# A change to a kernel

A Trainium2 kernel in raw Bass. Each change is traced through the code before it is run; then its result is given, and at the end why.

## The inputs

From the reference program:

~~~python
D_MODEL = 1024
BATCH = 1
SEQ = 1024
DEPTH = 1
DEC_BATCH = 1
DEC_SEQ = 32
PAST_LEN = 1024
CHUNK = 64
D_MIX = D_MODEL
GDN_WIDTH = D_MIX // 2
GDN_HEAD_DIM = 128
GDN_HEADS = GDN_WIDTH // GDN_HEAD_DIM
CONV_W = 4
QKV_A = 3 * GDN_WIDTH
DIFF_WIDTH = D_MIX - GDN_WIDTH
DIFF_HEAD_DIM = 64
DIFF_HEADS = DIFF_WIDTH // (2 * DIFF_HEAD_DIM)
DIFF_V_DIM = 2 * DIFF_HEAD_DIM
Q_BLOCK = 128
N_BUCKETS = 32
REL_MAX_DIST = 128
PEER_HEADS = 8
N_KEYS = 128
N_EXPERTS = N_KEYS * N_KEYS
PEER_D_KEY = 256
PEER_HALF = PEER_D_KEY // 2
PEER_TOPK = 16
PEER_BLOCK = 256
EPS = 1e-6
F32 = jnp.float32
OFF_Z = QKV_A
OFF_A = OFF_Z + GDN_WIDTH
OFF_B = OFF_A + GDN_HEADS
OFF_QB = OFF_B + GDN_HEADS
OFF_KB = OFF_QB + DIFF_WIDTH
OFF_VB = OFF_KB + DIFF_WIDTH
IN_COLS = OFF_VB + DIFF_WIDTH
kernel_name = 'hybrid_gdn_diffattn_peer_stream'
~~~

The reference program's inputs, by name, type and shape:

~~~text
x_prompt: float32 [1, 1024, 1024]
x_sample: float32 [1, 32, 1024]
c_prompt: float32 [1, 1024]
c_sample: float32 [1, 1024]
cache_k: float32 [1, 1, 1024, 4, 128]
cache_v: float32 [1, 1, 1024, 4, 128]
state_gdn: float32 [1, 1, 4, 128, 128]
state_conv: float32 [1, 1, 3, 1536]
w_ada: float32 [1, 1024, 6144]
b_ada: float32 [1, 6144]
norm1: float32 [1, 1024]
norm2: float32 [1, 1024]
w_in: float32 [1, 1024, 3592]
conv_w: float32 [1, 4, 1536]
a_log: float32 [1, 4]
dt_bias: float32 [1, 4]
gdn_onorm: float32 [1, 128]
lam_q1: float32 [1, 64]
lam_k1: float32 [1, 64]
lam_q2: float32 [1, 64]
lam_k2: float32 [1, 64]
diff_subln: float32 [1, 128]
w_out: float32 [1, 1024, 1024]
peer_wq: float32 [1, 1024, 2048]
peer_keys: float32 [1, 8, 2, 128, 128]
peer_u: float32 [1, 16384, 1024]
peer_v: float32 [1, 16384, 1024]
rel_table: float32 [32, 4]
final_norm: float32 [1024]
~~~

## The kernel

This version passes the check below. Parts that the changes do not touch are left out, as marked.

~~~python
import math
from collections import Counter
from contextlib import ExitStack
import numpy as np
import concourse.bass as bass
from concourse import mybir
FP32 = mybir.dt.float32
U32 = mybir.dt.uint32
ACT = mybir.ActivationFunctionType
ALU = mybir.AluOpType
AX = mybir.AxisListType
P = 128
D = 1024
DC = D // P
SEQ = 1024
NT = SEQ // P
NTILES = NT + 1
LS = 32
# ... lines 19 to 31 left out
PH = 8
TOPK = 16
PAIRS = 80
NSLOT = PH * TOPK
# ... lines 36 to 40 left out
def before(t, unit=1):
# ... lines 42 to 83 left out
def condition(nc, g, d):
    with ExitStack() as ctx, Memory(nc, ctx) as m:
        GC = 512
        NG = 2 * D // GC
# ... lines 88 to 91 left out
        xs = m.sb("xs", [P, D])
        sq = m.sb("sq", [P, D])
# ... lines 94 to 108 left out
        PS = g["PS"]
        block = m.block()
        @block.sync
        def _(sp):
            row = 0
            for name in ("c_prompt", "c_sample", "b_ada", "norm1"):
                rows = d[name][0, 0:2 * D if name == "b_ada" else D].rearrange("(k p) -> k p", p=P)
# ... lines 116 to 127 left out
        def _(act):
            xr = d["x_prompt"][0].rearrange("(t p) c -> p t c", p=P)
            act.wait_ge(zeroed, 1)
            act.dma_start(xs[0:LS, :], d["x_sample"][0]).then_inc(ld_sample, 16)
# ... lines 132 to 157 left out
        def _(pool):
# ... lines 159 to 163 left out
            pool.affine_select(out=g["rowmask"][:, :], in_=g["ones"][:, 0:1], compare_op=ALU.is_ge, fill=0.0, base=LS - 1,
# ... lines 165 to 189 left out
        def _(dve):
# ... lines 191 to 194 left out
            dve.tensor_scalar(ms[:, :], ms[:, :], 1.0 / D, EPS, ALU.mult, ALU.add).then_inc(mean_done, 1)
# ... lines 196 to 207 left out
class Modulation:
    GC = 512
    ROW = {2: G1, 3: B2, 4: S2, 5: G2}
    def __init__(self, g, d, m, groups, bufs, banks):
# ... lines 212 to 215 left out
        if self.scaled:
            self.n2 = m.sb("mod_n2", [2, D])
# ... lines 218 to 223 left out
        row = self.d["b_ada"][0, first * self.GC:(first + count) * self.GC].partition_broadcast(2)
# ... lines 225 to 238 left out
        last = pe.matmul(self.g["PS"][0:2, self.banks[i % len(self.banks)], :], self.g["cS"][:, :, k], self.bufs[i % len(self.bufs)][:, k, :],
                         start=(k == 0), stop=(k == DC - 1))
# ... lines 241 to 243 left out
        n, at = self.groups[i], self.out[:, i, :]
# ... lines 245 to 247 left out
        sums = dve.tensor_tensor(at, self.g["PS"][0:2, self.banks[i % len(self.banks)], :], self.bias[:, i, :], ALU.add)
# ... lines 249 to 258 left out
def project(nc, g, d):
    with ExitStack() as ctx, Memory(nc, ctx) as m:
        xt = g["xt"]
        xn = m.sb("xn", [P, D])
# ... lines 263 to 275 left out
        PS = g["PS"]
# ... lines 277 to 324 left out
        def _(act):
            for n in ("xn_ready", "group_sbuf", "z_silu", "conv_silu", "squares", "root"):
                act.sem_inc(s[n], 1)
            def normalise(t):
                act.wait_ge(dma["x_loaded"], now(t, 16))
                act.wait_ge(s["hT_psum"], before(t))
                act.activation(xn[:, :], xt[:, :], ACT.Copy, scale=g["rstd1"][:, bass.ds(t, 1)]).then_inc(s["xn_ready"], 1)
# ... lines 332 to 453 left out
def deltanet(nc, g, d):
    with ExitStack() as ctx, Memory(nc, ctx) as m:
# ... lines 456 to 489 left out
        S = m.sb("S", [P, H, P])
# ... lines 491 to 502 left out
        PS = g["PS"]
        ident, ones = g["ident"], g["ones"]
# ... lines 505 to 512 left out
        def bank(b, w=H * P):
# ... lines 514 to 516 left out
        def row(x, n=H):
# ... lines 518 to 610 left out
        def _(act):
# ... lines 612 to 616 left out
            act.activation(sp1[:, :, :], sp1[:, :, :], ACT.Exp, scale=-1.0).then_inc(act_gates, 1)
# ... lines 618 to 784 left out
        def _(dve):
# ... lines 786 to 810 left out
            def body(i, p, levels, state, rows):
                t, b, q = i + 1, i - 1, 1 - p
                def level(l):
                    if not levels:
                        return
                    for a in range(PAIRS):
                        if l == 0:
# ... lines 818 to 820 left out
                            continue
# ... lines 822 to 898 left out
SLOTS = [NSLOT] * NT + [NSLOT // 4]
RING = 7
DIAGS = 4
# ... lines 902 to 906 left out
EVERY = ((PROJECT_AT, DELTA_AT, 4, (0, 1, 2)), (DELTA_AT, ATTEND_AT, 4, (0,)), (ATTEND_AT, NSLOT * FRONT, 3, (0,)))
class Between:
    def __init__(self, emit, count, lag=0):
        self.emit, self.count, self.lag, self.at = emit, count, lag, 0
# ... lines 911 to 927 left out
def group(t):
    return int(t == NT)
def number(t, n):
    return t * NSLOT + n
def on_dve(c):
    return 3 * LAG < c % NSLOT < NSLOT - 1 and any(a <= c < b and c % few in some for a, b, few, some in EVERY)
class Attention:
    QKB, YB, TB, KB = 7, 6, (4, 5), (2, 3)
    KW = [P * (t + 1) for t in range(NT)] + [PAST + LS]
    def __init__(self, nc, g, d, m, t0, t1, wout, V, base, step, pace=1.0):
        self.g, self.d, self.pace = g, d, pace
        self.t0, self.t1, self.n = t0, t1, (t1 - t0) * H
        self.wout = m.sb("wout", [P, DC, D]) if wout is None else wout
        self.V = m.sb("V", [P, NTILES, 512]) if V is None else V
        self.base, self.step = base, step
        self.KT = m.sb("KT", [P, H, min(t1, NT) * P + (LS if t1 > NT else 0)])
# ... lines 944 to 951 left out
        self.sc = m.sb("sc", [P, 3, min(t1, NT) * P + (LS if t1 > NT else 0)])
# ... lines 953 to 959 left out
        self.xs = m.sb("xs", [P, 2, LS])
# ... lines 961 to 965 left out
        self.x1 = m.sb("x1", [P, D])
        self.g1 = m.sb("g1", [P, D])
# ... lines 968 to 977 left out
    def at(self, n, off=0):
# ... lines 979 to 1012 left out
    def sync(self, sp, more=()):
        g, d, s, t0 = self.g, self.d, self.s, self.t0
        rest = g["rest"]
        tiles = range(self.t1 - t0)
# ... lines 1017 to 1029 left out
        def residual():
            for tl in tiles:
# ... lines 1032 to 1034 left out
                else:
                    sp.dma_start(self.x1[0:LS, :], d["x_sample"][0]).then_inc(s["x_in"], 16)
                if tl == 0 or t == NT:
                    sp.dma_start(self.g1[:, :], g["modrows"][group(t), G1].partition_broadcast(P)).then_inc(s["g1_in"], 16)
# ... lines 1039 to 1063 left out
    def scalar(self, act):
        s, n_heads = self.s, self.n
        PS, KT, qz, sc, aT, mT = self.g["PS"], self.KT, self.qz, self.sc, self.aT, self.mT
# ... lines 1067 to 1080 left out
        def keys_queries():
            for n in range(n_heads):
                yield self.at(n, -6)
                t, h = self.tile(n), n % H
                kw = P if t < NT else LS
# ... lines 1086 to 1104 left out
        def transposed():
            for n in range(n_heads):
                for r, blocks in enumerate(self.rounds(n)):
# ... lines 1108 to 1112 left out
                    if blocks[0] == NT:
                        act.activation(aT[0:LS, NT, :], bank[0:LS, 0:P], ACT.Copy).then_inc(s["t_sb"], 1)
# ... lines 1115 to 1138 left out
        def extra():
            for n in range(n_heads):
                if self.tile(n) == NT:
# ... lines 1142 to 1144 left out
                    act.activation(self.xs[:, :, :], PS[:, self.TB[(fills[0] - 1) % 2], 0:2 * LS].rearrange("p (j c) -> p j c", j=2),
                                   ACT.Copy).then_inc(s["t_sb"], 1)
        return [start(), keys(), keys_queries(), extra(), exponentials(), transposed(), norms(), mixed()]
    def tensor(self, pe):
        g, s, n_heads = self.g, self.s, self.n
        PS, ident, KT, qz, sc, aT, mT = g["PS"], g["ident"], self.KT, self.qz, self.sc, self.aT, self.mT
        SK = PS[:, :, :].rearrange("p b c -> p (b c)")
# ... lines 1152 to 1180 left out
        def scores():
            for n in range(n_heads):
                t, h = self.tile(n), n % H
                K = self.KW[t]
                for j in range(2):
# ... lines 1186 to 1190 left out
                    for c in range(0, min(K, 1024), 512):
                        cw = min(512, K - c)
                        a = self.score_at(n, j, c)
                        last = pe.matmul(SK[:, a:a + cw], qz[:, j, :], KT[:, h, c:c + cw], start=True, stop=True)
                    last.then_inc(s["scores"], 1)
                    if t == NT and j == 0:
                        bank = next_bank()
                        for i in range(2):
                            last = pe.matmul(bank[:, i * LS:(i + 1) * LS], qz[:, i, :], KT[:, h, PAST:PAST + LS], start=True, stop=True)
                        last.then_inc(s["t_psum"], 1)
                        of_extra[n] = fills[0]
        def transposes():
            for n in range(n_heads):
                for r, blocks in enumerate(self.rounds(n)):
# ... lines 1205 to 1209 left out
                    for k, b in enumerate(blocks):
                        if b == NT:
                            last = pe.transpose(bank[0:LS, 0:P], a[:, PAST:PAST + LS], ident[:, :])
# ... lines 1213 to 1260 left out
    def vector(self, dve):
        g, s, n_heads = self.g, self.s, self.n
        PS, sc, ls, inv = g["PS"], self.sc, self.ls, self.inv
        SK = PS[:, :, :].rearrange("p b c -> p (b c)")
# ... lines 1265 to 1276 left out
        def scores():
            for n in range(n_heads):
# ... lines 1279 to 1282 left out
                for j in range(2):
# ... lines 1284 to 1292 left out
                    if far:
                        dve.tensor_scalar(row[:, 0:far], SK[:, a:a + far], SCALE, self.cfar[:, h:h + 1], ALU.mult, ALU.add)
                    if t == NT:
                        dve.wait_ge(s["t_sb"], self.of_extra[n])
                        dve.scalar_tensor_tensor(row[:, PAST:PAST + LS], self.xs[:, j, :], SCALE, self.bias[:, h, P:P + LS], ALU.mult, ALU.add)
                    b0 = 0 if t else P
                    dve.scalar_tensor_tensor(row[:, far:far + near], SK[:, a + far:a + far + near], SCALE,
# ... lines 1300 to 1304 left out
                dve.tensor_reduce(self.mx[:, n % 2, :], sc[:, first:first + 2, 0:K], AX.X, ALU.max, negate=True).then_inc(s["max_ready"], 1)
# ... lines 1306 to 1364 left out
class Router:
    @staticmethod
    def sems(m):
        names = ("x1_in square mean root rstd h2a h2b h2_ready stored hT_psum hT_sb q_psum q_sb sc_psum sc_sb m1 i1 r1 m2 i2 cand "
                 "c1 ci1 cr1 c2 ci2 eighth single middle shifts pair first split places fi oh1 oh2 e_sum idx_ready gsub gexp gsum ginv gate_ready key_in key_ps key_sb rows")
# ... lines 1370 to 1372 left out
    def __init__(self, nc, g, d, m, stage, routes, banks=((2, 3), (4, 5), (2, 3)), streamed=False):
# ... lines 1374 to 1380 left out
        self.h2r = m.sb("h2r", [P, D])
# ... lines 1382 to 1389 left out
        self.ab = m.sb("abi", [P, 2, NSLOT], U32)
        self.abf = m.sb("abf", [P, 2, NSLOT])
        self.ef = m.sb("ef", [P, 2, NSLOT])
        self.ssr = m.sb("ssr", [P, 1])
        self.gs = m.sb("gs", [P, PH])
        self.rows = m.sb("rows", [P, 2, D])
# ... lines 1396 to 1409 left out
        at = self.wq[:, b % 2, :, :] if self.streamed else self.wq[:, :, b * 512:(b + 1) * 512]
        sp.dma_start(at, wv[:, :, b * 512:(b + 1) * 512]).then_inc(self.r[f"wq{b}"], 16)
    def sync_of_one(self, sp, stored, first, free):
        r, (rt, w0, w1) = self.r, self.routes[0]
        def at(p):
            return w0 + p * (w1 - w0) / NSLOT
# ... lines 1416 to 1437 left out
    def sync(self, sp):
        g, r = self.g, self.r
        for rt in self.routed:
# ... lines 1441 to 1447 left out
            if group(rt):
# ... lines 1449 to 1462 left out
    def route_scalar(self, act, rt, w0, w1):
        r, q, PS = self.r, rt, self.g["PS"]
        SK = PS[:, :, :].rearrange("p b c -> p (b c)")
        def at(p):
            return w0 + p * (w1 - w0) / NSLOT
# ... lines 1468 to 1482 left out
        act.activation(self.h2r[:, :], self.h2r[:, :], ACT.Copy, scale=self.ssr[:, 0:1]).then_inc(r["h2a"], 1)
        yield at(19)
        act.wait_ge(r["hT_psum"], q + 1)
        act.activation(self.h2T[:, :, :], SK[:, self.HBANK[0] * 512:(self.HBANK[1] + 1) * 512].rearrange("p (k c) -> p k c", c=P), ACT.Copy).then_inc(r["hT_sb"], 1)
# ... lines 1487 to 1500 left out
    def route_tensor(self, pe, rt, w0, w1):
        r, q, PS, ident = self.r, rt, self.g["PS"], self.g["ident"]
        SK = PS[:, :, :].rearrange("p b c -> p (b c)")
        def at(p):
            return w0 + p * (w1 - w0) / NSLOT
# ... lines 1506 to 1518 left out
        for c in range(DC):
            last = pe.transpose(SK[:, (self.HBANK[0] * 4 + c) * P:(self.HBANK[0] * 4 + c + 1) * P], self.h2r[:, c * P:(c + 1) * P], ident[:, :])
# ... lines 1521 to 1550 left out
    def route_vector(self, dve, rt, w0, w1):
        r, q, g = self.r, rt, self.g
        PS, sc, v, ix, ixf, tv, ti = g["PS"], self.sc, self.v, self.ix, self.ixf, self.tv, self.ti
# ... lines 1554 to 1558 left out
        def at(p):
            return w0 + p * (w1 - w0) / NSLOT
        yield at(4)
        dve.wait_ge(r["square"], q + 1)
        dve.tensor_scalar(self.ssr[:, :], self.ssr[:, :], 1.0 / D, EPS, ALU.mult, ALU.add).then_inc(r["mean"], 1)
# ... lines 1564 to 1568 left out
        dve.wait_ge(r["rows"], 16 * (1 + self.stage + group(rt)))
# ... lines 1570 to 1663 left out
        dve.tensor_copy(ixf[:, :, :], ix[:, :, :]).then_inc(r["fi"], 1)
# ... lines 1665 to 1668 left out
        dve.wait_ge(r["fi"], q + 1)
        iv = ixf[:, :, :].rearrange("p (h two) k -> p h two k", two=2)
        for j in range(2):
            if j:
                dve.wait_ge(r["e_sum"], 2 * q + 1)
            dve.tensor_tensor(c3, bc(g["iota"][:, :].unsqueeze(1), [P, NSLOT, TOPK]), bc(self.abf[:, j, :].unsqueeze(2), [P, NSLOT, TOPK]),
# ... lines 1675 to 1680 left out
            dve.tensor_reduce(self.ef[:, j, :], c3, AX.X, ALU.add).then_inc(r["e_sum"], 1)
# ... lines 1682 to 1686 left out
        dve.tensor_reduce(self.gs[:, :], gt, AX.X, ALU.add).then_inc(r["gsum"], 1)
# ... lines 1688 to 1697 left out
class Experts:
    HBANK = 6
    def __init__(self, nc, g, d, m):
        self.g, self.d = g, d
        self.steps = [(t, 0, SLOTS[t]) for t in range(NTILES)] + [(None, 0, 0)]
        self.r = g["route"]
        names = "h2_psum taken scaled x2 square mean root rstd yn yw fold1 folded dotted gelu coef diag v_used summed x1e_in fin_in g2_in packed"
# ... lines 1705 to 1707 left out
        self.uv_in = [m.sem(f"e_uv_in{j}") for j in range(RING)]
# ... lines 1709 to 1712 left out
    def h2_loads(self, t):
        return sum(64 if group(u) else 16 for u in range(t % 2, t + 1, 2) if not from_router(u))
# ... lines 1715 to 1722 left out
    def pool(self, pool):
# ... lines 1724 to 1726 left out
        def g2_row(t):
            pool.dma_start(g["g2"][:, :], g["modrows"][group(t), G2].partition_broadcast(P)).then_inc(f["g2_in"], 16)
        def start_tile(t):
# ... lines 1730 to 1732 left out
            if t >= 2:
                pool.wait_ge(f["dotted"], number(t - 2, SLOTS[t - 2]))
            if not group(t):
                pool.dma_start(g["h2e"][:, t % 2, :], g["h2_scratch"][t]).then_inc(self.h2_in[t % 2], 16)
                return
            k = SLOTS[NT]
            for q in range(4):
                pool.dma_start(g["h2e"][q * LS:(q + 1) * LS, t % 2, :], g["h2_scratch"][t, 0:LS]).then_inc(self.h2_in[t % 2], 16)
            pool.wait_ge(r["idx_ready"], t + 1)
            pool.wait_ge(r["gate_ready"], t + 1)
            for q in range(4):
                pool.dma_start(g["idx_s"][q * LS:(q + 1) * LS, :], idx[0:LS, t % HELD, q * k:(q + 1) * k]).then_inc(f["packed"], 16)
                pool.dma_start(g["gate_s"][q * LS:(q + 1) * LS, :], gate[0:LS, t % HELD, q * k:(q + 1) * k]).then_inc(f["packed"], 16)
        def gather(c):
            t, n = (NT, c - number(NT, 0)) if c >= number(NT, 0) else divmod(c, NSLOT)
            if n == 0 and group(t):
                pool.wait_ge(f["packed"], 16 * 8)
            elif n == 0:
                pool.wait_ge(r["idx_ready"], t + 1)
            at = g["idx_s"][:, n:n + 1] if group(t) else idx[:, t % HELD, n:n + 1]
            self.v_free(pool, c - RING)
            pool.indirect_dma_start(out=g["uvbuf"][:, c % RING, :], out_offset=None, in_=d["peer_uv"],
                                    in_offset=bass.IndirectOffsetOnAxis(ap=at, axis=0)).then_inc(self.uv_in[c % RING], 16)
        def tiles():
            yield -1
            g2_row(0)
            start_tile(0)
            for t in range(1, NTILES):
                yield number(t, 0 if group(t) else -16)
                start_tile(t)
        def finish():
            for t in range(NTILES):
                end = number(t, SLOTS[t])
                yield end + 4
                some(pool, self.y_out, 16 * t)
                pool.dma_start(g["ye"][:, :], g["x1_scratch"][t]).then_inc(f["x1e_in"], 16)
                if t == 0:
                    yield end + 15
                    pool.dma_start(g["fnorm"][:, :], d["final_norm"].partition_broadcast(P)).then_inc(f["fin_in"], 16)
                if t == NT - 1:
                    yield end + 20
                    pool.wait_ge(f["x2"], t + 1)
                    g2_row(NT)
                yield end + 40
                pool.wait_ge(f["yw"], t + 1)
                if group(t):
                    pool.dma_start(d["y_s"][0], g["ye"][0:LS, :]).then_inc(self.y_out, 16)
                else:
                    pool.dma_start(yv[t], g["ye"][:, :]).then_inc(self.y_out, 16)
        slots = Between(gather, number(NT, SLOTS[NT]))
        weave(slots, tiles(), finish())
        slots.rest()
        pool.wait_ge(self.y_out, 16 * NTILES)
    def row(self, turn, parts=(), lag=0):
        emits, woven, at = [], list(parts), 0
        def shifted(part, by):
            for p in part:
                yield p + by
        for k, (t, lo, hi) in enumerate(self.steps):
            slot, flush, more = turn(k)
            emits += [(slot, n, flush if n == hi - lo - 1 else None) for n in range(hi - lo)]
            woven += [shifted(x, at) for x in more]
            at += hi - lo
        def emit(n):
            slot, n, flush = emits[n]
            slot(n)
            if flush:
                flush()
        slots = Between(emit, at, lag)
        weave(slots, *woven)
        slots.rest()
    def scalar(self, act, k):
        t, lo, hi = self.steps[k]
        f, g, fi = self.f, self.g, k - 1
        def diagonal(n):
            c = number(t, lo + n)
            of = slice(lo + n, lo + n + 1)
            by = g["gate_s"][:, of] if group(t) else g["gate"][:, t % HELD, of]
            act.wait_ge(f["dotted"], c + 1)
            act.activation(g["acts"][:, of], g["dots"][:, of], ACT.Gelu).then_inc(f["gelu"], 1)
            act.wait_ge(f["gelu"], c + 1)
            act.activation(g["coef"][:, of], g["acts"][:, of], ACT.Copy, scale=by).then_inc(f["coef"], 1)
            if not on_dve(c):
# ... lines 1816 to 1822 stand in the diff
                if from_router(t):
                    act.wait_ge(self.r["h2_ready"], t + 1)
                    rows = self.router.h2r[:, :]
                else:
                    act.wait_ge(self.h2_in[t % 2], self.h2_loads(t))
                    rows = g["h2e"][:, t % 2, :]
                act.activation(g["PS"][:, self.HBANK:self.HBANK + 2, :].rearrange("p b c -> p (b c)"), rows, ACT.Copy).then_inc(f["h2_psum"], 1)
            if n == 0 and group(t):
                act.wait_ge(f["packed"], 16 * 8)
            elif n == 0:
                act.wait_ge(self.r["gate_ready"], t + 1)
            diagonal(n)
        def finish():
            yield 8
            act.wait_ge(f["x2"], fi + 1)
            act.activation(g["yacc"][:, :], g["ye"][:, :], ACT.Square, accum_out=g["sse"][:, :]).then_inc(f["square"], 1)
            yield 12
            act.wait_ge(f["mean"], fi + 1)
            act.activation(g["sse"][:, :], g["sse"][:, :], ACT.Sqrt).then_inc(f["root"], 1)
            yield 17
            act.wait_ge(f["rstd"], fi + 1)
            act.activation(g["ye"][:, :], g["ye"][:, :], ACT.Copy, scale=g["sse"][:, 0:1]).then_inc(f["yn"], 1)
        return slot, None, [finish()] if k else []
    def tensor(self, pe, k):
        t, lo, hi = self.steps[k]
        f, g, PS = self.f, self.g, self.g["PS"]
        def weighted(n):
            n = lo + n
            c = number(t, n)
            if on_dve(c):
                return
            at = self.on_pe(c)
            pe.wait_ge(f["diag"], at)
            pe.wait_ge(self.uv_in[c % RING], 16 * (c // RING + 1))
# ... lines 1857 to 1862 stand in the diff
        return weighted, None, []
    def vector(self, dve, k):
        t, lo, hi = self.steps[k]
        f, g, fi = self.f, self.g, k - 1
        PS = g["PS"]
        SK = PS[:, :, :].rearrange("p b c -> p (b c)")
        def weighted(n):
            c = number(t, n)
            dve.wait_ge(f["coef"], c + 1)
            dve.wait_ge(self.uv_in[c % RING], 16 * (c // RING + 1))
            some(dve, f["summed"], self.on_dve(c) - 1)
            rows, by = g["uvbuf"][:, c % RING, D:2 * D], g["coef"][:, n:n + 1]
            if any(on_dve(number(t, x)) for x in range(n)):
                dve.scalar_tensor_tensor(g["yacc"][:, :], rows, by, g["yacc"][:, :], ALU.mult, ALU.add).then_inc(f["summed"], 1)
            else:
                some(dve, f["square"], t)
                dve.tensor_scalar(g["yacc"][:, :], rows, by, None, ALU.mult).then_inc(f["summed"], 1)
        def slot(n):
            if n == 0:
                if not from_router(t):
                    dve.wait_ge(self.h2_in[t % 2], self.h2_loads(t))
                if in_psum(t):
                    dve.wait_ge(f["h2_psum"], self.in_psum_to(t))
            c = number(t, lo + n)
            h2 = SK[:, self.HBANK * 512:self.HBANK * 512 + D] if in_psum(t) else g["h2e"][:, t % 2, :]
            dve.wait_ge(self.uv_in[c % RING], 16 * (c // RING + 1))
            dve.scalar_tensor_tensor(g["uvbuf"][:, c % RING, 0:D], g["uvbuf"][:, c % RING, 0:D], 1.0, h2, ALU.mult, ALU.mult,
                                     accum_out=g["dots"][:, lo + n:lo + n + 1]).then_inc(f["dotted"], 1)
            if n >= BEHIND and on_dve(c - BEHIND):
                weighted(lo + n - BEHIND)
        def flush():
            for n in range(hi - BEHIND, hi):
                if on_dve(number(t, n)):
                    weighted(n)
        def finish():
            y, acc, end = g["ye"][:, :], g["yacc"][:, :], number(fi, SLOTS[fi] - 1)
            yield LAG + 0.5
            some(dve, f["square"], fi)
# ... lines 1901 to 1907 stand in the diff
                some(dve, f["summed"], self.on_dve(end))
                dve.tensor_tensor(acc, SK[:, 0:D], acc, ALU.add).then_inc(f["taken"], 1)
                yield LAG + 1.5
                dve.wait_ge(f["taken"], fi + 1)
                dve.tensor_tensor(acc, acc, g["g2"][:, :], ALU.mult).then_inc(f["scaled"], 1)
                dve.wait_ge(f["scaled"], sum(any(on_dve(number(u, n)) for n in range(SLOTS[u])) for u in range(fi + 1)))
            else:
                dve.tensor_tensor(acc, SK[:, 0:D], g["g2"][:, :], ALU.mult).then_inc(f["taken"], 1)
            yield LAG + 2.5
            dve.wait_ge(f["taken"], fi + 1)
            dve.wait_ge(f["x1e_in"], 16 * (fi + 1))
            dve.tensor_tensor(y, y, acc, ALU.add).then_inc(f["x2"], 1)
            yield 12
            dve.wait_ge(f["square"], fi + 1)
            dve.tensor_scalar(g["sse"][:, :], g["sse"][:, :], 1.0 / D, EPS, ALU.mult, ALU.add).then_inc(f["mean"], 1)
            yield 16
            dve.wait_ge(f["root"], fi + 1)
            dve.reciprocal(g["sse"][:, :], g["sse"][:, :]).then_inc(f["rstd"], 1)
            yield 21
            dve.wait_ge(f["fin_in"], 16)
            dve.wait_ge(f["yn"], fi + 1)
            dve.tensor_tensor(y, y, g["fnorm"][:, :], ALU.mult).then_inc(f["yw"], 1)
        return slot, flush, [finish()] if k else []
    def folding(self, dve):
        f, g = self.f, self.g
        dve.tensor_reduce(g["fold_s"][:, :], g["ident"][:, :].rearrange("p (r c) -> p c r", r=4), AX.X, ALU.add).then_inc(f["fold1"], 1)
        dve.wait_ge(f["fold1"], 1)
        dve.tensor_copy(g["fold"][:, :].rearrange("p (r c) -> p r c", r=4), bc(g["fold_s"][:, :].unsqueeze(1), [P, 4, LS])).then_inc(f["fold1"], 1)
    def folded(self, pe):
# ... lines 1937 to 1943 stand in the diff
    BLOCKS, GROUPS, ZED, TAIL, SAMPLE = 12, 3, 3, 4, 8
    TAPS = 2 * (CONV_W - 1) * 12
    def __init__(self, nc, g, d, m, t0, base, steps, kept):
        self.g, self.d, self.t0, self.n = g, d, t0, NTILES - t0
        n = self.n
        self.rows, self.z, self.ab = kept
        self.units = [(b // 4, b) for b in range(self.BLOCKS)] + [(self.ZED, i) for i in range(n)]
        self.units += [(self.SAMPLE, c) for c in range(3)] + [(self.TAIL, 0)] + [(c, i) for c in (5, 6, 7) for i in range(n)]
        self.base, self.steps = base, steps
        self.long = (n - 1) * P
        self.cols = self.long + LS
        self.half = self.cols // 2
        self.wide = self.cols + 2 * (CONV_W - 1)
        self.xt = self.rows[:, :, :, :, :].rearrange("p t j h c -> p t (j h c)")[:, :, 0:D]
        self.hT = m.sb("hT", [P, DC, n * P])
        self.w = m.sb("wst", [P, 2, DC, 512])
        self.wab = m.sb("wab", [P, DC, 8])
        self.st = m.sb("st", [P, 3, 512])
        self.small = m.sb("taps_rows", [self.TAPS + CONV_W * 12, P])
        self.taps = m.sb("taps", [P, self.TAPS + CONV_W * 12])
        self.yT = m.sb("yT", [P, 3, self.wide])
        self.acc = m.sb("accT", [P, 2, self.wide - 3])
        self.cT = m.sb("cT2", [P, 2, self.long])
        self.cS = m.sb("cS2", [P, self.BLOCKS, LS])
        self.tails = m.sb("tails", [P, 2, CONV_W - 1, 12])
        self.ends = self.small[0:self.TAPS, :]
        self.ss = m.sb("ssp", [P, 2, n - 1])
        self.rs = m.sb("rsp", [P, 2, n - 1])
        self.sqs = self.acc[0:LS, :, 0:H * P].rearrange("p c (h x) -> p c h x", h=H) if self.wide > H * P else m.sb("sqs", [LS, 2, H, P])
        self.sss = m.sb("sss", [LS, 2, H])
        self.rss = m.sb("rss", [LS, 2, H])
        names = ("zeroed small_in taps_psum taps_sb normal hT_psum hT_sb y_psum y_sb tapped sum silu t_psum squares mean root rstd normed v_rows "
                 "s_squares s_mean s_root s_rstd wab_in ends_psum ends_sb out_stored")
        self.s = {x: m.sem("q_" + x) for x in names.split()}
        self.w_in = [m.sem(f"q_w_in{j}") for j in range(2)]
        self.x_in = [m.sem(f"q_x_in{i}") for i in range(n)]
        self.kept = [m.sem(f"q_kept{j}") for j in range(3)]
    def at(self, k, off=0):
        return self.base + min(k, self.BLOCKS) * self.steps[0] + max(0, k - self.BLOCKS) * self.steps[1] + off
    def half_step(self, k):
        return self.steps[k >= self.BLOCKS] / 2
    def columns(self, c):
        return c * 512 if c < self.TAIL else QKV + RQ + (c - 5) * 512
    def stored(self, k):
        return max(0, k - self.units.index((5, 0)) + 1)
    def bank(self, k):
        return self.g["PS"][:, self.YB[k % 2][0], :]
    def sync(self, sp):
        g, d, s, t0, n = self.g, self.d, self.s, self.t0, self.n
        groups = [0, 1, 2, 3, 5, 6, 7]
        wv = d["w_in"][0].rearrange("(k p) c -> p k c", p=P)
        half = self.TAPS // 2
        def weights(j):
            a = self.columns(groups[j])
            sp.dma_start(self.w[:, j % 2, :, :], wv[:, :, a:a + 512]).then_inc(self.w_in[j % 2], 16)
        def streams():
            yield -1
            sp.dma_start(self.small[0:half, :], g["pre"][t0 * P:t0 * P + 3, :].rearrange("j (b c) -> (j b) c", c=P)).then_inc(s["small_in"], 16)
            sp.dma_start(self.small[half:2 * half, :], d["state_conv"][0, 0].rearrange("j (b c) -> (j b) c", c=P)).then_inc(s["small_in"], 16)
            sp.dma_start(self.small[2 * half:, :], d["conv_w"][0].rearrange("j (b c) -> (j b) c", c=P)).then_inc(s["small_in"], 16)
            for i in range(n - 1):
                sp.dma_start(self.xt[:, i, :], d["x_prompt"][0, (t0 + i) * P:(t0 + i + 1) * P, :]).then_inc(self.x_in[i], 16)
            weights(0)
            sp.wait_ge(s["zeroed"], 1)
            sp.dma_start(self.xt[0:LS, n - 1, :], d["x_sample"][0]).then_inc(self.x_in[n - 1], 16)
            yield self.at(0, 1)
            sp.wait_ge(s["hT_psum"], n)
            weights(1)
            sp.dma_start(self.wab[:, :, :], wv[:, :, QKV + RA:QKV + RQ]).then_inc(s["wab_in"], 16)
            for j in range(2, len(groups)):
                k = max(x for x, (c, _) in enumerate(self.units) if c == groups[j - 2])
                yield self.at(k, self.half_step(k) + 0.3)
                sp.wait_ge(s["y_psum"], k + 1)
                weights(j)
        def kept():
            for k, (c, i) in enumerate(self.units):
                if self.TAIL < c < self.SAMPLE:
                    yield self.at(k, self.half_step(k) + 1.7)
                    sp.wait_ge(s["y_sb"], k + 1)
                    j, a = self.stored(k) - 1, self.columns(c) - QKV
# ... lines 2024 to 2037 left out
    def scalar(self, act):
        g, s, n = self.g, self.s, self.n
        PS, long, half = g["PS"], self.long, self.half
        halos = self.taps[:, 0:self.TAPS].rearrange("p (s j b) -> p s j b", s=2, j=3)
        def normal():
            for i in range(n):
# ... lines 2044 to 2046 left out
                act.activation(self.xt[:, i, :], self.xt[:, i, :], ACT.Copy, scale=g["rstd1"][:, t:t + 1]).then_inc(s["normal"], 1)
        def products():
            for k, (c, i) in enumerate(self.units):
                if c == self.SAMPLE:
                    yield from sample(k, i)
                    continue
# ... lines 2053 to 2055 left out
                if c < self.GROUPS:
# ... lines 2057 to 2062 left out
                    act.activation(yT[:, 6 + long:6 + long + LS], y2[:, long - half:half], ACT.Copy)
# ... lines 2064 to 2075 left out
        def sample(k, c):
# ... lines 2077 to 2079 left out
            if c == 2:
                act.activation(self.rows[0:LS, n - 1, c, :, :], bank[0:LS, :].rearrange("p (h c) -> p h c", h=H), ACT.Copy).then_inc(s["y_sb"], 1)
                return
            for h in range(H):
                last = act.activation(self.sqs[:, c, h, :], bank[0:LS, h * P:(h + 1) * P], ACT.Square, accum_out=self.sss[:, c, h:h + 1])
# ... lines 2085 to 2087 left out
            act.activation(self.rss[:, c, :], self.sss[:, c, :], ACT.Sqrt, scale=float(P) if c == 0 else 1.0).then_inc(s["s_root"], 1)
            yield self.at(k, 3.4)
            act.wait_ge(s["s_rstd"], c + 1)
            for h in range(H):
                last = act.activation(self.rows[0:LS, n - 1, c, h, :], bank[0:LS, h * P:(h + 1) * P], ACT.Copy, scale=self.rss[:, c, h:h + 1])
            last.then_inc(s["y_sb"], 1)
        def convolved():
            for k in range(1, self.BLOCKS, 2):
# ... lines 2096 to 2100 left out
                for b in two:
                    act.activation(self.cT[:, b % 2, :], self.acc[:, b % 2, 0:long], ACT.Silu)
                    act.activation(self.cS[:, b, :], self.acc[:, b % 2, 3 + long:3 + long + LS], ACT.Silu).then_inc(s["silu"], 1)
# ... lines 2104 to 2113 left out
                if k < 8:
# ... lines 2115 to 2117 left out
                    act.activation(self.rs[:, :, :], self.ss[:, :, :], ACT.Sqrt, scale=float(P) if k < 4 else 1.0).then_inc(s["root"], 1)
# ... lines 2119 to 2123 left out
    def tensor(self, pe):
        g, s, n = self.g, self.s, self.n
        PS, ident, half = g["PS"], g["ident"], self.half
        SK = PS[:, :, :].rearrange("p b c -> p (b c)")
# ... lines 2128 to 2132 left out
        def tiles():
            for i in range(n):
# ... lines 2135 to 2137 left out
                for k in range(DC):
                    a = self.XB[0] * 512 + k * P
                    last = pe.transpose(SK[:, a:a + P], self.xt[:, i, k * P:(k + 1) * P], ident[:, :])
                last.then_inc(s["hT_psum"], 1)
        def products():
            for k, (c, i) in enumerate(self.units):
# ... lines 2144 to 2148 left out
                if c == self.TAIL:
# ... lines 2150 to 2156 left out
                    continue
                if c == self.SAMPLE:
                    pe.wait_ge(s["silu"], 4 * i + 4)
                    for h in range(H):
                        last = pe.transpose(bank[0:LS, h * P:(h + 1) * P], self.cS[:, 4 * i + h, :], ident[:, :])
                    last.then_inc(s["y_psum"], 1)
                    continue
# ... lines 2164 to 2194 left out
    def vector(self, dve):
        g, s, n = self.g, self.s, self.n
        PS, wide = g["PS"], self.wide
        SK = PS[:, :, :].rearrange("p b c -> p (b c)")
# ... lines 2199 to 2204 left out
        def tiles():
            for i in range(n):
# ... lines 2207 to 2209 left out
                for k in range(DC):
                    a = self.XB[0] * 512 + k * P
                    last = dve.tensor_scalar(self.hT[:, k, i * P:(i + 1) * P], SK[:, a:a + P], g["scT"][:, t, k:k + 1], g["shT"][:, t, k:k + 1], ALU.mult, ALU.add)
# ... lines 2213 to 2251 left out
class Delta:
# ... lines 2253 to 2275 left out
        self.S = m.sb("S", [P, 2, H, P])
# ... lines 2277 to 2297 left out
    def row(self, x, n=H):
        return bc(x.unsqueeze(1), [P, n, P])
    def state(self, i):
        return self.S[:, group(self.t0 + i), :, :]
    def sync(self, sp):
# ... lines 2303 to 2320 left out
        def outputs():
# ... lines 2322 to 2325 left out
            sp.dma_start(d["new_k_s"][0, 0].rearrange("p h c -> p (h c)"), rest[NT, 0:LS, RK:RV]).then_inc(s["out_done"], 16)
            sp.dma_start(d["new_v_s"][0, 0].rearrange("p h c -> p (h c)"), rest[NT, 0:LS, RV:REST]).then_inc(s["out_done"], 16)
# ... lines 2328 to 2333 left out
    def scalar(self, act):
        s, n = self.s, self.n
        def start():
            yield 4
            act.wait_ge(s["gates_in"], 2)
            act.activation(self.sp1[:, :, :], self.sp1[:, :, :], ACT.Exp, scale=-1.0).then_inc(s["act_gates"], 1)
# ... lines 2340 to 2398 left out
        PS, ident, ones = g["PS"], g["ident"], g["ones"]
# ... lines 2400 to 2469 left out
    def levels_tensor(self, pe, i):
        g, s, p = self.g, self.s, i % 2
        PS, ident = g["PS"], g["ident"]
        for l in range(self.LEVELS):
# ... lines 2474 to 2482 left out
            if l == 0:
                continue
# ... lines 2485 to 2500 left out
        PS, ident = g["PS"], g["ident"]
# ... lines 2502 to 2611 left out
    def levels_vector(self, dve, i):
        g, s, p = self.g, self.s, i % 2
        PS, ident = g["PS"], g["ident"]
        for l in range(self.LEVELS):
# ... lines 2616 to 2628 left out
            if l == 0:
# ... lines 2630 to 2635 left out
                continue
# ... lines 2637 to 2645 left out
class Stream:
# ... lines 2647 to 2655 left out
    def chain(self, eng, of):
        for n, (place, stage, _) in enumerate(self.stages):
            first = True
            for p in merged(of(stage), place):
# ... lines 2660 to 2708 left out
def attend_first(nc, g, d, t1):
    with ExitStack() as ctx, Memory(nc, ctx) as m:
# ... lines 2711 to 2720 left out
        def at(p):
            return route[1] + p * (route[2] - route[1]) / NSLOT
# ... lines 2723 to 2753 left out
            for i in range(2):
                for k in range(DC):
                    yield at(82 + 10 * i + k)
                    late.product(pe, i, k)
        def mod_vector(dve):
            for i in range(3):
                yield begun[i] + ENDED + 1
                mod.add(dve, i)
            for i in range(2):
                yield at(104 + 3 * i)
                late.add(dve, i)
        def route_loads_free(sp):
            sp.wait_ge(mod.psum, 3)
            sp.wait_ge(mod.stored, 48)
        @block.sync
        def _(sp):
            a.small_loads(sp)
            sp.dma_start(a.bias[:, :, :], g["relskew"][:, P - 1:P - 1 + P * (WREL - 1)].rearrange("h (p w) -> p h w", p=P)[:, :, 0:2 * P]).then_inc(a.s["bias_in"], 16)
            a.sync(sp, [mod_loads(sp), mod_stores(sp), router.sync_of_one(sp, stored, begun[2] + ENDED + 4, route_loads_free)])
        @block.gpsimd
        def _(pool):
            weave(Between(None, 0), a.setup(pool))
        @block.scalar
        def _(act):
            weave(Between(None, 0), *a.scalar(act), *router.scalar(act))
        @block.tensor
        def _(pe):
            weave(Between(None, 0), *a.tensor(pe), mod_tensor(pe), *router.tensor(pe))
        @block.vector
        def _(dve):
            weave(Between(None, 0), *a.vector(dve), mod_vector(dve), *router.vector(dve))
def rel_onehot():
    rel = np.arange(WREL) - 255
    nb = NB // 2
    max_exact = nb // 2
    n = np.abs(rel)
    large = max_exact + (np.log(np.maximum(n, 1).astype(np.float32) / np.float32(max_exact))
                         / np.float32(math.log(128 / max_exact)) * np.float32(nb - max_exact)).astype(np.int32)
    bucket = np.where(rel > 0, nb, 0) + np.where(n < max_exact, n, np.minimum(large, nb - 1))
    return (np.arange(NB)[:, None] == bucket[None, :]).astype(np.float32)
def build(nc, d):
    with ExitStack() as ctx:
        m = Memory(nc, ctx)
        g = {}
        ctx.enter_context(nc.allow_non_contiguous_dma(reason="small vectors laid out as columns"))
        g["PS"] = ctx.enter_context(nc.psum_tensor("PS", [P, 8, 512], FP32))
        g["ident"] = m.sb("ident", [P, P])
        g["ones"] = m.sb("ones", [P, P])
        g["rowmask"] = m.sb("rowmask", [P, 1])
        g["iota"] = m.sb("iota", [P, TOPK])
        g["cS"] = m.sb("cS", [P, 2, DC])
        g["rstd1"] = m.sb("rstd1", [P, NTILES])
        g["scT"] = m.sb("scT", [P, NTILES, DC])
        g["shT"] = m.sb("shT", [P, NTILES, DC])
        g["pre"] = nc.dram_tensor("pre_scratch", [SEQ + 3 + P + 3, QKV], FP32, kind="Internal").ap()
        g["qkv"] = nc.dram_tensor("qkv_scratch", [NTILES, P, QKV], FP32, kind="Internal").ap()
        g["rest"] = nc.dram_tensor("rest_scratch", [NTILES, P, REST], FP32, kind="Internal").ap()
        g["relskew"] = nc.dram_tensor("relskew_scratch", [H, P * WREL], FP32, kind="Internal").ap()
        g["x1_scratch"] = nc.dram_tensor("x1_scratch", [NTILES, P, D], FP32, kind="Internal").ap()
        g["h2_scratch"] = nc.dram_tensor("h2_scratch", [NTILES, P, D], FP32, kind="Internal").ap()
        g["oa_scratch"] = nc.dram_tensor("oa_scratch", [NTILES, P, 512], FP32, kind="Internal").ap()
        g["masks"] = nc.dram_tensor("masks_scratch", [P, 9 * P], FP32, kind="Internal").ap()
        g["state"] = nc.dram_tensor("state_scratch", [P, 512], FP32, kind="Internal").ap()
        g["modrows"] = nc.dram_tensor("modrows_scratch", [2, 4, D], FP32, kind="Internal").ap()
        for eng in (nc.sync, nc.vector, nc.gpsimd):
            PASSED[eng.engine] = m.sem("passed_" + str(eng.engine).split(".")[-1])
        with ExitStack() as early, Memory(nc, early) as me:
            g["xt"] = me.sb("xt", [P, D])
            g["w_in"] = me.sb("w_in_sb", [P, DC, IN_COLS])
            g["ld_win"] = [me.sem(f"ld_win{n}") for n in range(8)]
            condition(nc, g, d)
            project(nc, g, d)
        g["idx"] = m.sb("idx", [P, HELD, NSLOT], U32)
        g["gate"] = m.sb("gate", [P, HELD, NSLOT])
        g["route"] = Router.sems(m)
        with ExitStack() as mid, Memory(nc, mid) as mm:
            g["wout"] = mm.sb("wout", [P, DC, D])
            g["V"] = mm.sb("V", [P, FRONT, 512])
            g["wout_loaded"], g["v_loaded"] = mm.sem("wout_loaded"), mm.sem("v_loaded")
            deltanet(nc, g, d)
            attend_first(nc, g, d, FRONT)
        for name, shape in (("uvbuf", [P, RING, 2 * D]), ("h2e", [P, 2, D]), ("fnorm", [P, D]), ("ye", [P, D]), ("yacc", [P, D]),
                            ("g2", [P, D]), ("sse", [P, 1]), ("dots", [P, NSLOT]),
                            ("diag", [P, DIAGS, P]), ("gate_s", [P, NSLOT // 4]), ("fold", [P, P])):
            g[name] = m.sb(name, shape)
        g["acts"] = g["coef"] = g["dots"]
        g["fold_s"] = g["gate_s"]
        g["idx_s"] = m.sb("idx_s", [P, NSLOT // 4], U32)
        stream(nc, g, d)
_OUTS = [("y_p", (1, SEQ, D)), ("y_s", (1, LS, D)),
         ("new_k_p", (1, 1, SEQ, H, P)), ("new_v_p", (1, 1, SEQ, H, P)), ("new_gdn_p", (1, 1, H, P, P)),
         ("new_conv_p", (1, 1, CONV_W - 1, QKV)),
         ("new_k_s", (1, 1, LS, H, P)), ("new_v_s", (1, 1, LS, H, P)), ("new_gdn_s", (1, 1, H, P, P)),
         ("new_conv_s", (1, 1, CONV_W - 1, QKV))]
def kernel(**inputs):
    import concourse.bacc as bacc
    from concourse.bass_utils import run_bass_kernel_spmd
    nc = bacc.Bacc("TRN2", target_bir_lowering=False, num_devices=1)
    arrays = {name: np.ascontiguousarray(a) for name, a in inputs.items()}
    arrays["onehot"] = rel_onehot()
    arrays["peer_uv"] = np.concatenate([arrays.pop("peer_u")[0], arrays.pop("peer_v")[0]], axis=-1)
    d = {name: nc.dram_tensor("in_" + name, a.shape, mybir.dt.from_np(a.dtype), kind="ExternalInput").ap() for name, a in arrays.items()}
    for name, shape in _OUTS:
        d[name] = nc.dram_tensor("out_" + name, shape, FP32, kind="ExternalOutput").ap()
    NAMED.clear()
    build(nc, d)
    r = run_bass_kernel_spmd(nc, [{"in_" + name: a for name, a in arrays.items()}], core_ids=[0])
    return tuple(r.results[0]["out_" + name] for name, _ in _OUTS)
~~~

## The check

Each version is built for the chip and then run in the instruction-level simulator with its race detector on. The run must end, and the outputs must be finite and agree with the reference within bounds. A version can fail by a data race, a semaphore race, a deadlock, NaN or inf, wrong values, a read of memory that it has not written, or a refusal by the build. The simulator fills memory that was never written with NaN and refuses most reads of bytes that still belong to an earlier tile.

## Change 1, to the kernel above

~~~diff
--- before.py
+++ after.py
@@ -1816,7 +1816,10 @@
                 at = self.on_pe(c) - 1
                 act.wait_ge(f["coef"], c + 1)
                 some(act, f["v_used"], at - DIAGS + 1)
-                act.activation(g["diag"][:, at % DIAGS, :], g["ident"][:, :], ACT.Copy, scale=g["coef"][:, of]).then_inc(f["diag"], 1)
+                if group(t):
+                    act.activation(g["diag"][:, at % DIAGS, 0:LS], g["fold"][:, 0:LS], ACT.Copy, scale=g["coef"][:, of]).then_inc(f["diag"], 1)
+                else:
+                    act.activation(g["diag"][:, at % DIAGS, :], g["ident"][:, :], ACT.Copy, scale=g["coef"][:, of]).then_inc(f["diag"], 1)
         def slot(n):
             if n == 0 and in_psum(t):
                 some(act, f["dotted"], number(t, 0))
@@ -1857,6 +1860,11 @@
             if n == 0:
                 some(pe, f["taken"], t)
             for h in range(2):
+                if group(t):
+                    k = h + 2 * (n % 2)
+                    last = pe.matmul(PS[k * LS:(k + 1) * LS, 0, :], g["diag"][:, (at - 1) % DIAGS, 0:LS], g["uvbuf"][:, c % RING, D + h * 512:D + (h + 1) * 512],
+                                     start=(n < 2), stop=(n >= SLOTS[t] - 2))
+                    continue
                 last = pe.matmul(PS[:, h, :], g["diag"][:, (at - 1) % DIAGS, :], g["uvbuf"][:, c % RING, D + h * 512:D + (h + 1) * 512],
                                  start=(n == 0), stop=(n == SLOTS[t] - 1))
             last.then_inc(f["v_used"], 1)
@@ -1901,7 +1909,7 @@
             dve.wait_ge(f["g2_in"], 16 * (1 + group(fi)))
             dve.wait_ge(f["v_used"], self.on_pe(end))
             if group(fi):
-                dve.tensor_copy(g["h2e"][:, fi % 2, :], SK[:, 0:D]).then_inc(f["fold1"], 1)
+                dve.tensor_copy(g["h2e"][:, fi % 2, 0:512], SK[:, 0:512]).then_inc(f["fold1"], 1)
                 dve.wait_ge(f["folded"], 1)
                 dve.tensor_tensor(acc, SK[:, 2 * 512:4 * 512], g["g2"][:, :], ALU.mult).then_inc(f["taken"], 1)
             elif any(on_dve(number(fi, n)) for n in range(SLOTS[fi])):
@@ -1937,7 +1945,8 @@
         f, g, PS = self.f, self.g, self.g["PS"]
         pe.wait_ge(f["fold1"], 3)
         for c in range(2):
-            last = pe.matmul(PS[:, 2 + c, :], g["fold"][:, :], g["h2e"][:, NT % 2, c * 512:(c + 1) * 512], start=True, stop=True)
+            for k in (c, c + 2):
+                last = pe.matmul(PS[:, 2 + c, :], g["fold"][k * LS:(k + 1) * LS, :], g["h2e"][k * LS:(k + 1) * LS, NT % 2, 0:512], start=(k == c), stop=(k == c + 2))
         last.then_inc(f["folded"], 1)
 class Projection:
     XB, YB, TB = (2, 3), ((4, 5), (2, 3)), (6, 7)
~~~

### Trace

1. The hunks, in order.
 - ACT `diagonal`: for `group(t)` it writes `diag[:, at % DIAGS, 0:LS]` from `fold[:, 0:LS]`, scaled by `coef`. `diag` still increments once.
 - PE `weighted`: for `group(t)` the output is `PS[k*LS:(k+1)*LS, 0, :]` with `k = h + 2*(n % 2)`, using bank 0 only, start at `n < 2`, stop at `n >= 30`.
 - DVE `finish`: the copy into `h2e[:, 0, ...]` shrinks from 1024 to 512 columns.
 - PE `folded`: two matmuls per `c`, K = 32, from partitions `k*LS`, into bank `2 + c`.

2. Contents of `fold`. `folding` reduces `ident` viewed as `p c r`, so `fold_s[p, c]` is 1 where `p % 32 == c`. The copy repeats this four times. The new `diag[p, m]` is therefore coef[p] where `p % 32 == m`. The product has 32 rows, and row m already sums partitions m, m+32, m+64 and m+96. That is the fold across the four packed quarters, done early.

3. Is `fold` written before ACT first reads it, near c = 1024? Its writer is `folding` on DVE, which increments `fold1` twice. ACT has no wait on `fold1`; it waits `dotted >= c + 1`, then its own `gelu` and `coef`. The call of `folding` is in left-out lines. However, `fold_s` is `gate_s`, which Pool fills by DMA before slot 0 of tile 8. A later `folding` would overwrite the gates, and no printed line guards against that. An early call on the same DVE queue is what the aliasing supports. A DVE `dotted` increment of tile 8 would then follow the `fold` copy. The unseen call is not counted as a fault.

4. Diag slots. Tile 8 has 32 slots, c = 1024 to 1055. `some(act, f["v_used"], at - DIAGS + 1)` precedes either branch, so an old slot is free before it is written. PE waits `diag >= at` and reads exactly columns 0:32, the ones just written. Stale columns 32:128 from tile 7 are never read. The ACT operands are SBUF fp32 of [128, 32] on both sides, with a [P, 1] scale, which is legal.

5. PE loop by hand.
 - n = 0: h = 0 gives k = 0 at partitions 0-31; h = 1 gives k = 1 at 32-63. Both have start True.
 - n = 1: k = 2 and 3, at 64-95 and 96-127, start True.
 - n = 14: k = 0 and 1 accumulate.
 - n = 30: k = 0 and 1 stop. n = 31: k = 2 and 3 stop.
 
 Could the start at n = 1 erase the sums of n = 0? The Trainium skill (PSUM) limits the clearing to the bank times the 32-partition quadrants written. Quadrants 2 and 3 are disjoint from 0 and 1, so the sums survive.

6. Do these overlapping column tiles collide in bank 0? All have K = 128, so they differ only in column position. Different column tiles may use one bank on disjoint partitions at once. Output starts 0, 32, 64 and 96 are the legal positions. `continue` skips only the old matmul; `last.then_inc(f["v_used"], 1)` still fires once per slot, on the h = 1 product.

7. Reuse of bank 0 after tile 7. PE at n = 0 has `some(pe, f["taken"], t)`, which is 8, so DVE has taken tile 7 out. The n = 1 quadrants come later on the same queue. At the end DVE waits `v_used` up to `self.on_pe(end)` and then reads `SK[:, 0:512]`, exactly bank 0. All four quadrants have been written, and bank 1 is no longer needed.

8. The copy to `h2e[:, 0, 0:512]`. Its increment takes `fold1` from 2 to 3, and PE waits for 3. PE reads columns 0:512 only, so nothing unwritten or left from h2 enters. The old readers of slot 0 are the DVE dots, or the ACT copy that DVE waits for through `h2_psum`; both precede this copy.

9. Arithmetic of `folded`. For c = 0, k = 0 then 2: quadrant 0 holds h = 0 even slots and quadrant 2 holds h = 0 odd slots, and the result goes to bank 2. For c = 1, k = 1 then 3: the h = 1 halves go to bank 3. `fold[k*32 + r, m]` selects r = m % 32, so each sum reaches all four row copies. Start at `k == c` and stop at `k == c + 2` form a proper group in program order. As values they agree with the old fold up to rounding, and DVE's read of banks 2 and 3 still follows `folded >= 1`.

10. Which part of the array runs each of these? The operands start at partition `k*LS` with 32 rows, so the row tile is 32k. For c = 0 the first matmul is row tile 0 and the second is row tile 64. Both write `PS[:, 2, :]`, all 128 partitions and 512 columns. For c = 1 row tiles 32 and 96 both write `PS[:, 3, :]`. Is there a wait between the members of a pair? The loop body is only `last = pe.matmul(...)`, and the sole increment comes after both loops. The old code used one K = 128 matmul per bank, so this pair is new.

11. Does PE queue order suffice? The skill's TensorE page says tiles on distinct row groups run concurrently, starting about 4 ns apart, while a 512-column product streams for hundreds of ns. The PSUM page says different row tiles cannot access one bank at the same time and software must synchronise them. It measures a `PSUM_COLLISION` for row tiles of one tiling mode in one bank and quadrant at four or more fp32 columns. Here there are 512 columns, the same 32-row mode and all four quadrants. In-order completion does not separate the streams. No printed line does either, so this is an unordered bank conflict.

12. Could something in the pair order it anyway? The second matmul has start False and adds to the first's result, but a dependency through PSUM creates no semaphore. Bank 2 against bank 3 between c = 0 and c = 1 is harmless, since those are different banks. Only the pairs within a bank remain exposed.

13. Weighing. The slot loop, the semaphore counts, the diag rotation and the 512-column copy close. The accumulation values are right if the matmuls run one after another. The fault left is the accumulation of row tiles 0/64 in bank 2 and 32/96 in bank 3 with no wait between. It is met on every schedule at the tail of the sample tile. The forecast is a bank conflict reported as a race. The doubt is whether the simulator's detector models two TensorE writes from different row tiles; if it takes queue order as enough, the version would pass.

Verdict before the run: it fails with a data race (chance of passing: 45 in 100).

### Result

The version failed with a data race.

~~~text
PsumBankConflict: PSUM bank conflict (core 0): PE WRITE(PS) and the earlier PE WRITE(PS) both use PSUM bank 2, partitions 0-31, and nothing orders them: the earlier instruction is PE instruction #5936 and engine PE is only synchronized with PE instructions through #5935. PSUM collision: two Tensor Engine matmuls from different row tiles (stationary operands at SBUF partitions 0 and 64, tiling mode 32x128) write the same PSUM bank quadrant (partitions 0-127 and 0-127) without ordering. The PE array runs different row tiles of one tiling mode concurrently; on trn2 this is NRT error 1004 (PSUM_COLLISION) at 4 or more fp32 columns per matmul and silently wrong sums at 1-2 columns.
Prior Instruction I-24776 :  PE Matmult wait:S[e_fold1]>=3 out=[dt.float32@PS_set+1024:[[4096, 128], [1, 512]]] in=[dt.float32@h2e_set:[[2048, 32], [1, 512]], dt.float32@fold_set:[[128, 32], [1, 128]]] start_tensor_calc=True stop_tensor_calc=False tile_size=(32, 128) tile_position=(0, 0) 
Current Instruction I-24777 :  PE Matmult out=[dt.float32@PS_set+1024:[[4096, 128], [1, 512]]] in=[dt.float32@h2e_set+131072:[[2048, 32], [1, 512]], dt.float32@fold_set+8192:[[128, 32], [1, 128]]] start_tensor_calc=False stop_tensor_calc=True tile_size=(32, 128) tile_position=(64, 0) 
~~~

## Trying a fix

Steps 10 to 12 found this fault: I-24776 and I-24777 are the k = 0 and k = 2 matmuls of `folded`, row tiles 0 and 64 in bank 2. The same missing wait exposes row tiles 32 and 96 in bank 3. Each second member needs a wait on its first.

~~~diff
--- before.py
+++ after.py
@@ -1911,5 +1911,5 @@
             if group(fi):
                 dve.tensor_copy(g["h2e"][:, fi % 2, 0:512], SK[:, 0:512]).then_inc(f["fold1"], 1)
-                dve.wait_ge(f["folded"], 1)
+                dve.wait_ge(f["folded"], 4)
                 dve.tensor_tensor(acc, SK[:, 2 * 512:4 * 512], g["g2"][:, :], ALU.mult).then_inc(f["taken"], 1)
             elif any(on_dve(number(fi, n)) for n in range(SLOTS[fi])):
@@ -1947,6 +1947,7 @@
         for c in range(2):
             for k in (c, c + 2):
-                last = pe.matmul(PS[:, 2 + c, :], g["fold"][k * LS:(k + 1) * LS, :], g["h2e"][k * LS:(k + 1) * LS, NT % 2, 0:512], start=(k == c), stop=(k == c + 2))
-        last.then_inc(f["folded"], 1)
+                if k > c:
+                    pe.wait_ge(f["folded"], 2 * c + 1)
+                pe.matmul(PS[:, 2 + c, :], g["fold"][k * LS:(k + 1) * LS, :], g["h2e"][k * LS:(k + 1) * LS, NT % 2, 0:512], start=(k == c), stop=(k == c + 2)).then_inc(f["folded"], 1)
 class Projection:
     XB, YB, TB = (2, 3), ((4, 5), (2, 3)), (6, 7)
~~~

Each matmul now increments `folded` on completion. The k = 2 matmul waits for 1 and the k = 3 matmul for 3, so both pairs are ordered. The count ends at 4, which DVE now awaits before it reads banks 2 and 3. Every increment a wait does not count is issued after it, so no semaphore race arises. What remains is a hidden second fault, such as the unseen call of `folding`, and that looks unlikely. Chance of passing: 90 in 100.

The patched version passed the check.

The run confirms that ordering each same-bank pair closes the report; the patched version was not run on a chip. It cures the fault and keeps the early fold and the 512-column copy. It also orders more than the fault needs: the k = 1 product waits for k = 0, and k = 3 for k = 2, which use other banks. No run tested the second wait alone. The doubt about the call of `folding` rested on left-out lines.

## Why change 1 failed

The rule that decides the case is in the message and in the Trainium skill's PSUM page: different row tiles may not write one bank and quadrant at once, and software must order them. `start`/`stop` and queue order do not do that. Before the change, one K = 128 matmul per bank left no second row tile. A chip would be harmed: the skill page measures error 1004 at four or more fp32 columns.

The trace in hindsight. The forecast before the first run named the right failure, though it gave a pass 45 in 100. Steps 10 and 11 decided it.

Step 13's doubt, whether the detector "models two TensorE writes from different row tiles", is settled: it does. Step 3 left the call of `folding` to left-out lines; the patched version keeps ACT's read of `fold` and draws no report, so that order holds in the simulator. Steps 5 and 6, four column tiles starting and accumulating in bank 0, also stand in the patched version; the simulator accepts them, and for the chip they rest on the skill page's quadrant rule.

To carry over. When one K = 128 matmul is split into accumulating matmuls on operand slices at different start partitions, check whether their row tiles differ while writing one PSUM bank and quadrant. Within one tiling mode, queue order and `start`/`stop` flags do not order such a pair, nor any other two matmuls from different row tiles that write one bank and quadrant, accumulating or not. A wait on the completion of the earlier, or an explicit drain between the two, orders them; a bank of its own for the later one also cures it.
